# A change to a kernel

A Trainium2 kernel in Tile. Each change is traced through the code before it is run; then its result is given, and at the end why.

## The reference

~~~python
import jax, jax.numpy as jnp
from jax import lax
import numpy as np
D_MODEL = 1024
BATCH = 1
SEQ = 1024
DEPTH = 2
HEAD_DIM = 64
DSW_GROUPS = ((128, 1), (512, 4), (2048, 16))
DSW_HEADS_PER_GROUP = 4
DSW_HEADS = DSW_HEADS_PER_GROUP * len(DSW_GROUPS)
SB_HEADS = D_MODEL // (4 * HEAD_DIM)
W_A = DSW_HEADS * HEAD_DIM
W_B = SB_HEADS * HEAD_DIM
OUT_A = DSW_HEADS_PER_GROUP * HEAD_DIM
OUT_B = W_B
N_IN = 3 * W_A + 3 * W_B + 2 * D_MODEL
BLOCK = 128
D_FF = 2816
CONV_WIDTH = 3
RMS_EPS = 1e-6
kernel_name = "hybrid_dilated_stickbreaking_gated_block"
def rmsnorm(x, g):
    xf = x.astype(jnp.float32)
    y = xf * lax.rsqrt(jnp.mean(xf * xf, axis=-1, keepdims=True) + RMS_EPS)
    return (y * g.astype(jnp.float32)).astype(x.dtype)
def alibi_slopes(n):
    return jnp.asarray(2.0 ** (-8.0 * np.arange(1, n + 1) / n), dtype=jnp.float32)
def dilated_window_attention(q, k, v, slopes, window, dilation):
    B, S, H, hd = q.shape
    W = window // dilation
    L = S // dilation
    nb = -(-L // W)
    Lp = nb * W
    def to_sub(a):
        a = a.reshape(B, L, dilation, H, hd).transpose(0, 2, 3, 1, 4)
        return jnp.pad(a, ((0, 0), (0, 0), (0, 0), (0, Lp - L), (0, 0)))
    def windows(a):
        ap = jnp.pad(to_sub(a), ((0, 0), (0, 0), (0, 0), (W, 0), (0, 0))).reshape(B, dilation, H, nb + 1, W, hd)
        return jnp.concatenate([ap[:, :, :, :-1], ap[:, :, :, 1:]], axis=-2)
    qs = to_sub(q).reshape(B, dilation, H, nb, W, hd)
    kw = windows(k)
    vw = windows(v).astype(jnp.float32)
    scores = jnp.einsum('brhnqc,brhnkc->brhnqk', qs, kw).astype(jnp.float32) * (hd ** -0.5)
    qi = jnp.arange(W)[:, None]
    kj = jnp.arange(2 * W)[None, :]
    delta = qi + W - kj
    key_sub = (jnp.arange(nb) * W - W)[:, None, None] + kj[None]
    valid = (delta >= 0) & (delta <= W) & (key_sub >= 0)
    bias = -slopes[:, None, None, None] * (delta * dilation).astype(jnp.float32)
    scores = jnp.where(valid, scores + bias, -jnp.inf)
    mx = jnp.max(scores, axis=-1, keepdims=True)
    p = jnp.exp(scores - mx)
    den = jnp.sum(p, axis=-1, keepdims=True)
    o = jnp.einsum('brhnqk,brhnkc->brhnqc', p, vw) / den
    lse = (mx + jnp.log(den))[..., 0]
    o = o.reshape(B, dilation, H, Lp, hd)[:, :, :, :L].transpose(0, 3, 1, 2, 4).reshape(B, S, H, hd)
    lse = lse.reshape(B, dilation, H, Lp)[:, :, :, :L].transpose(0, 3, 1, 2).reshape(B, S, H)
    return o, lse
def dilated_mixture(q, k, v):
    B, S = q.shape[:2]
    slopes = alibi_slopes(DSW_HEADS)
    outs, lses = [], []
    for g, (window, dilation) in enumerate(DSW_GROUPS):
        hs = slice(g * DSW_HEADS_PER_GROUP, (g + 1) * DSW_HEADS_PER_GROUP)
        o, lse = dilated_window_attention(q[:, :, hs], k[:, :, hs], v[:, :, hs], slopes[hs], window, dilation)
        outs.append(o)
        lses.append(lse)
    alpha = jax.nn.softmax(jnp.stack(lses, axis=0), axis=0)
    o = jnp.sum(alpha[..., None] * jnp.stack(outs, axis=0), axis=0)
    return o.reshape(B, S, OUT_A).astype(q.dtype)
def stick_breaking_attention(q, k, v):
    B, S, H, hd = q.shape
    nq = S // BLOCK
    scale = hd ** -0.5
    qb = q.reshape(B, nq, BLOCK, H, hd).transpose(1, 0, 3, 2, 4)
    kt = k.transpose(0, 2, 1, 3)
    vt = v.transpose(0, 2, 1, 3).astype(jnp.float32)
    key_pos = jnp.arange(S)
    def block(args):
        q_blk, i = args
        z = jnp.einsum('bhqc,bhkc->bhqk', q_blk, kt).astype(jnp.float32) * scale
        qpos = i * BLOCK + jnp.arange(BLOCK)
        causal = key_pos[None, :] < qpos[:, None]
        log_stay = jnp.where(causal, jax.nn.log_sigmoid(-z), 0.0)
        later = lax.cumsum(log_stay, axis=3, reverse=True) - log_stay
        attn = jnp.where(causal, jnp.exp(jax.nn.log_sigmoid(z) + later), 0.0)
        return jnp.einsum('bhqk,bhkc->bhqc', attn, vt)
    o = lax.map(block, (qb, jnp.arange(nq)))
    return o.transpose(1, 0, 3, 2, 4).reshape(B, S, H * hd).astype(q.dtype)
def causal_depthwise_conv(a, w, b):
    S = a.shape[1]
    ap = jnp.pad(a, ((0, 0), (CONV_WIDTH - 1, 0), (0, 0)))
    y = b
    for i in range(CONV_WIDTH):
        y = y + ap[:, i:i + S] * w[i]
    return y
def setup_inputs(seed: int = 0) -> dict:
    key = jax.random.key(seed)
    ks = jax.random.split(key, 12)
    f32 = jnp.float32
    x = jax.random.normal(ks[0], (BATCH, SEQ, D_MODEL), f32)
    norm1 = 1.0 + 0.05 * jax.random.normal(ks[1], (DEPTH, D_MODEL), f32)
    w_in = jax.random.normal(ks[2], (DEPTH, D_MODEL, N_IN), f32) * D_MODEL ** -0.5
    b_gate = 0.01 * jax.random.normal(ks[3], (DEPTH, 2 * D_MODEL), f32)
    w_br = jax.random.normal(ks[4], (DEPTH, OUT_A + OUT_B, D_MODEL), f32) * OUT_A ** -0.5
    w_o = jax.random.normal(ks[5], (DEPTH, D_MODEL, D_MODEL), f32) * D_MODEL ** -0.5
    norm2 = 1.0 + 0.05 * jax.random.normal(ks[6], (DEPTH, D_MODEL), f32)
    w_up = jax.random.normal(ks[7], (DEPTH, D_MODEL, 2 * D_FF), f32) * D_MODEL ** -0.5
    conv_w = jax.random.normal(ks[8], (DEPTH, CONV_WIDTH, D_FF), f32) * CONV_WIDTH ** -0.5
    conv_b = 0.01 * jax.random.normal(ks[9], (DEPTH, D_FF), f32)
    w_down = jax.random.normal(ks[10], (DEPTH, D_FF, D_MODEL), f32) * D_FF ** -0.5
    norm_f = 1.0 + 0.05 * jax.random.normal(ks[11], (D_MODEL,), f32)
    return {"x": x, "norm1": norm1, "w_in": w_in, "b_gate": b_gate, "w_br": w_br, "w_o": w_o,
            "norm2": norm2, "w_up": w_up, "conv_w": conv_w, "conv_b": conv_b, "w_down": w_down,
            "norm_f": norm_f}
def reference(x, norm1, w_in, b_gate, w_br, w_o, norm2, w_up, conv_w, conv_b, w_down, norm_f):
    B, S, _ = x.shape
    splits = [W_A, 2 * W_A, 3 * W_A, 3 * W_A + W_B, 3 * W_A + 2 * W_B, 3 * W_A + 3 * W_B]
    for l in range(DEPTH):
        h = rmsnorm(x, norm1[l])
        proj = h @ w_in[l]
        qa, ka, va, qb, kb, vb, gate_pre = jnp.split(proj, splits, axis=-1)
        hd4 = lambda t, n: t.reshape(B, S, n, HEAD_DIM)
        o_a = dilated_mixture(hd4(qa, DSW_HEADS), hd4(ka, DSW_HEADS), hd4(va, DSW_HEADS))
        o_b = stick_breaking_attention(hd4(qb, SB_HEADS), hd4(kb, SB_HEADS), hd4(vb, SB_HEADS))
        gates = jax.nn.sigmoid(gate_pre + b_gate[l])
        g_a, g_b = gates[..., :D_MODEL], gates[..., D_MODEL:]
        merged = g_a * (o_a @ w_br[l, :OUT_A]) + g_b * (o_b @ w_br[l, OUT_A:])
        x = x + merged @ w_o[l]
        h2 = rmsnorm(x, norm2[l])
        up = h2 @ w_up[l]
        a, v = up[..., :D_FF], up[..., D_FF:]
        a = causal_depthwise_conv(a, conv_w[l], conv_b[l])
        x = x + (jax.nn.gelu(a, approximate=False) * v) @ w_down[l]
    return rmsnorm(x, norm_f)
_drawn_inputs = setup_inputs
def setup_inputs(seed=0):
    import zlib
    import numpy as np
    out = dict(_drawn_inputs(seed))
    spreads = {}
    factors = {'b_gate': 25.687, 'conv_b': 7.577}
    for name, (base, spread) in spreads.items():
        noise = np.random.default_rng([zlib.crc32(name.encode()), seed]).standard_normal(out[name].shape)
        drawn = base * np.exp(spread * noise) if base else spread * noise
        out[name] = __import__('jax').numpy.asarray(drawn.astype(out[name].dtype))
    for name, factor in factors.items():
        out[name] = (out[name] * factor).astype(out[name].dtype)
    return out
~~~

## The kernel

This version passes the check below. Parts that the changes do not touch are left out, as marked.

~~~python
from contextlib import nullcontext
import concourse.bass as bass
import concourse.tile as tile
from concourse import mybir
from concourse._compat import with_exitstack
from concourse.masks import make_identity
F32 = mybir.dt.float32
F32R = mybir.dt.float32r
I32 = mybir.dt.int32
BF16 = mybir.dt.bfloat16
AF = mybir.ActivationFunctionType
ALU = mybir.AluOpType
PSUM = bass.MemoryType.PSUM
DRAM = bass.MemoryType.DRAM
P = 128
T = 1024
D = 1024
KD = D // P
HF = 512
# ... lines 20 to 25 left out
SCALE = 0.125
# ... lines 27 to 33 left out
GROUPS = (2, 2, 3, 4)
# ... lines 35 to 37 left out
NO_SYNC = mybir.DependencyInfo(mybir.DependencyClass.NoSync, mybir.DependencyReason.DATA)
# ... lines 39 to 50 left out
AHEAD = 200
JOIN = 4
def f32(ap):
    return ap.bitcast(F32)
@with_exitstack
def trunk_kernel(ctx, tc, x, norm1, w_in, b_gate, w_br, w_o, norm2, w_up, conv_w, conv_b, w_down, norm_f, out, depth=None, probe=None):
# ... lines 57 to 60 left out
    cp = ctx.enter_context(tc.tile_pool(name="cp", bufs=1))
    sb = ctx.enter_context(tc.tile_pool(name="sb", bufs=1))
    ps = ctx.enter_context(tc.tile_pool(name="ps", bufs=2, space=PSUM))
    dr = ctx.enter_context(tc.tile_pool(name="dr", bufs=1, space=DRAM))
    ident = cp.tile([P, P], F32, name="ident")
    make_identity(nc, ident)
    ones = cp.tile([P, 1], F32, name="ones")
# ... lines 68 to 75 left out
    LAST = {}
    def masks():
# ... lines 78 to 86 left out
        one = dve.tensor_scalar(rem, rem, 3, None, ALU.bitwise_and)
        tc.add_manual_dep(one.ins, LAST["g0"], NO_SYNC, reason="in turn")
# ... lines 89 to 93 left out
    bg = cp.tile([P, 1, 16], F32, name="bg")
# ... lines 95 to 104 left out
    sq = [dr.tile([2, 2, 64, T], F32, name=f"sq{i}") for i in range(4)]
    sv = [dr.tile([P, n, KD, P], F32, name=f"sv{n}") for n in (4, 2, 2)]
    dn = [dr.tile([4, T], F32, name=f"dn{i}") for i in range(2)]
    def bank(tag, name):
        return ps.tile([P, 512], F32, tag=tag, name=name)
# ... lines 110 to 115 left out
    def split(hi, lo, src, turn=None, behind=None):
        one = act.copy(hi, src)
        if behind:
            tc.add_manual_dep(one.ins, behind[0], NO_SYNC, reason="behind")
        if turn == "is":
            LAST["act"] = one.ins.name
        elif turn == "waits" and "act" in LAST:
            tc.add_manual_dep(one.ins, LAST["act"], NO_SYNC, reason="in turn")
        two = dve.tensor_tensor(lo, src, f32(hi), ALU.subtract)
        if behind:
            tc.add_manual_dep(two.ins, behind[1], NO_SYNC, reason="behind")
# ... lines 127 to 129 left out
    def weights(src, cols, place=None, eng=None):
        per = 512 // cols
        got = []
        src = src.rearrange("(k p) n -> p k n", p=P)
        for r in range(0, KD, per):
            raw = sb.tile([P, per, cols], F32, tag="wr", bufs=NRAW, name="w_raw")
            nc.sync.dma_start(raw, src[:, r : r + per, :])
            if place:
                hi, lo = (x.rearrange("p (k c) -> p k c", c=cols)[:, r : r + per, :] for x in place)
            else:
                hi = sb.tile([P, per, cols], F32R, tag="wh", bufs=4, name="w_hi")
                lo = sb.tile([P, per, cols], F32R, tag="wl", bufs=4, name="w_lo")
# ... lines 142 to 148 left out
    def product(o, pairs, first=True, last=True, share=False):
# ... lines 150 to 184 left out
    class Dense:
# ... lines 186 to 212 left out
        def at(self, ahead, f):
            self.later.setdefault(self.count + ahead, []).append(f)
# ... lines 215 to 217 left out
        def fetch(self):
            def there(i):
# ... lines 220 to 294 left out
        def last(self, i):
# ... lines 296 to 305 left out
    def attend(dense, items):
        late = None
        for i, (name, first, rest, rate, make) in enumerate(items):
# ... lines 309 to 340 left out
            at = 0.0
            for j, f in enumerate(seq):
                if pending:
                    begin()
                    gap, at = max(1.0, (len(seq) - j) * 0.5 / max(1, len(nxt))), j
                if nxt and j >= at:
                    nxt.pop(0)()
                    at += gap
# ... lines 349 to 367 left out
    H = [[None, None], [None, None]]
    def h_part(n, k):
        return H[n][0][:, k, :], H[n][1][:, k, :]
    def new_h(n):
        H[n] = [
            sb.tile([P, KD, HF], F32R, tag=f"hh{n}", name=f"hh{n}"),
            sb.tile([P, KD, HF], F32R, tag=f"hl{n}", name=f"hl{n}"),
        ]
    X = [None, None]
    def xc(n, e, sub=slice(0, HF)):
        return X[n][e // 4][:, e % 4, sub]
    def x_move(n, out):
        for h in range(2):
            there = xs[n][:, 4 * h : 4 * h + 4, :]
            nc.sync.dma_start(*((there, X[n][h]) if out else (X[n][h], there)))
    def x_in(n, h):
        if h == 0:
            X[n] = [None, None]
# ... lines 386 to 398 stand in the diff
        x = xc(n, e, sub)
        act.mul(x, x, g1[:, 0, e : e + 1])
    def table(func, after):
        junk = sb.tile([P, 1], F32, tag="junk", name="junk")
        return act.activation(junk, after, func, bias=eps[:, 0:1], scale=0.0)
    S, B = {}, {}
    def kept_f32(n, e):
        i = e % 4
        if n == 0 or e < 2:
            if e % 2 == 0:
                B[n, e] = sb.tile([P, 2, HF], F32, **(dict(tag="ql", bufs=2) if n else dict(tag="p4", bufs=4)), name="b_f32")
# ... lines 410 to 412 left out
        else:
            B[n, e] = sb.tile([P, HF], F32, tag="bias", name="b_f32")
        return B[n, e]
    RAW = {}
    def raw_h(n):
        for k in range(2):
            x = quarter("h_raw") if n else big("h_raw").rearrange("p a (b c) -> p (a b) c", c=HF)
            RAW[n, k] = x
    def new_s(t):
        hi, lo = big("t_hi", F32R), big("t_lo", F32R)
        S[t] = [tuple(x.rearrange("p a (b c) -> p (a b) c", c=HF)[:, i, :] for x in (hi, lo)) for i in range(4)]
    def first_sum():
        new_s(3)
        for i in range(4):
            s3 = small("s3")
            dve.tensor_tensor(s3, B[0, 4 + i], B[0, i], ALU.subtract)
            split(*S[3][i], s3)
            yield
    def norm(n, gain, tag, then=None, keep=False, raw=False):
        acc = ACC[n]
        ss = sb.tile([P, 8], F32, tag="ss", bufs=2, name="ss")
        yield
        tot = bank(tag, "nrm_t")
        for c in range(4):
            pe.matmul(tot[:, c : c + 1], acc[:, c * P : (c + 1) * P], ones, start=True, stop=True, skip_group_check=True)
# ... lines 438 to 450 left out
        for e in range(KD):
            hf = kept_f32(n, e) if keep else RAW[n, e // 4][:, e % 4, :] if raw else small("hf")
            with tc.high_priority(offset=AHEAD) if keep and n else nullcontext():
                dve.scalar_tensor_tensor(hf, xc(n, e), gain[:, e : e + 1], rb, ALU.mult, ALU.mult)
                hi, lo = H[n][0][:, e, :], H[n][1][:, e, :]
                act.copy(hi, hf)
                LAST["h"] = dve.tensor_tensor(lo, hf, f32(hi), ALU.subtract).ins.name
            if e < KD - 1:
                yield
    R = {}
    def new_v(name):
        return [sb.tile([P, 4, 4, P], F32R, tag="ql", bufs=2, name=name) for _ in range(2)]
    def values_part(vt, w, ms):
        for m in ms:
            o = bank("ps", "v_ps")
            for j in range(2):
                t = 2 * m + j
                n, c = t // 4, t % 4
                tok = slice(c * P, (c + 1) * P)
                pairs = []
                for k in range(KD):
                    hh, hl = h_part(n, k)
                    pairs.append(((hh[:, tok], hl[:, tok]), w[k]))
# ... lines 474 to 479 left out
            two = dve.tensor_tensor(vv[:, :, :, 64:128], ov, f32(vv[:, :, :, 0:64]), ALU.subtract)
            LAST["head"] = one.ins.name, two.ins.name
            LAST["pair"] = one.ins.name
            if m % 2:
                LAST["sv"] = nc.sync.dma_start(sv[0][:, :, 2 * m - 2 : 2 * m + 2, :], f32(vt[m // 2])).ins.name
            yield
    def keep_kq(c, n, u, hi, lo):
        there = (sq if c else sk)[u // 2][:, :, :, n * HF : (n + 1) * HF]
        for x, src in enumerate((hi, lo)):
            nc.sync.dma_start(there[x].rearrange("s r t -> (s r) t"), f32(src))
    def in_parts(c, scale, hi, lo, x):
        if c:
            one = act.mul(hi, x, scale)
            two = dve.scalar_tensor_tensor(lo, x, scale, f32(hi), ALU.mult, ALU.subtract)
# ... lines 494 to 505 stand in the diff
    def head(l, dense=None):
        def place(n, name):
            x = [big(name, F32R) for _ in range(n)]
            return ([x[0][:, h, :] for h in range(2)] if n == 1 else [y.rearrange("p a b -> p (a b)") for y in x])
        wv = weights(w_in[l][:, OFF_VB : OFF_VB + 256], 256, place(2, "v_w")) if l else early.pop("wv")
# ... lines 511 to 521 left out
        for n in range(2):
            yield from kq_half(0, wk, n)
            yield from kq_half(1, wq, n)
            if n == 0 and not l:
                one = table(AF.Sigmoid, zero[:, 0:1])
                tc.add_manual_dep(one.ins, LAST["head"][0], NO_SYNC, reason="behind")
# ... lines 528 to 531 left out
    def scores(o, qt, ql, k):
        pe.matmul(o, qt, k, start=True, stop=False, skip_group_check=True)
        pe.matmul(o, ql, k, start=False, stop=True, skip_group_check=True)
    def parts(src, n, name):
        hi, lo = small(name + "h", F32R), small(name + "l", F32R)
        with tc.high_priority(offset=AHEAD):
            split(hi[:, :n], lo[:, :n], src[:, :n], "is")
        return hi, lo
    def fold(dst, o):
        n = o.shape[-1]
        tmp = small("fold")
        with tc.high_priority(offset=AHEAD):
            act.copy(tmp[0:64, :n], o[64:128, :])
            dve.tensor_tensor(dst, o[0:64, :], tmp[0:64, :n], ALU.add)
    SCANS = []
    def fetch_row(j):
        u, qp = j // 4, 3 - j % 4
        if j == 0:
# ... lines 550 to 552 left out
            tc.add_manual_dep(one.ins, LAST["again"], NO_SYNC, reason="behind")
# ... lines 554 to 563 left out
    def fetch_whole(v):
# ... lines 565 to 570 left out
        nc.sync.dma_start(f32(kv[:, 1, :]).rearrange("p (b c) -> p b c", c=P), sv[1 + v // 2][:, v % 2])
    def stick_item(dense, u, qp):
        q, k, v = R["slots"][:, qp], R["kv"][:, 0, :], R["kv"][:, 1, :]
        pr, s = divmod(u, 2)
        rows, st, shared, left = {}, {}, {}, []
        def score(a):
            L = P * (2 * qp + a + 1)
            bt = rows[a] = sb.tile([P, T], F32, tag="p4", bufs=4, name="beta")
            if a == 0:
                st[0] = sb.tile([P, 2, T], F32, tag="xa", bufs=4, name="stay")
            sv = st[0][:, a, :]
            for c1 in range(L, 0, -512):
# ... lines 583 to 586 left out
                with tc.high_priority(offset=AHEAD):
                    act.activation(bt[:, c0:c1], z[:, :w], AF.Sigmoid)
                    last = act.activation(sv[:, c0:c1], z[:, :w], AF.Sigmoid, scale=-1.0)
                    if (u, qp, a, c0) == (3, 0, 1, 0):
                        one = table(AF.Exp, zero[:, 0:1])
                        tc.add_manual_dep(one.ins, last.ins.name, NO_SYNC, reason="behind")
                    if c1 == L:
                        pool.affine_select(bt[:, L - P : L], bt[:, L - P : L], [[-1, P]], ALU.is_gt, 0.0, base=0, channel_multiplier=1)
                (SCANS if c1 == L else left).append((shared, bt, sv, c0, c1, L))
            if a:
                SCANS.extend(left)
                dense.rows += 1
                scans(2)
        def scans(most):
            while SCANS and most:
                most -= 1
                _, bt, sv, c0, c1, L = SCANS.pop(0)
                rev = sv[:, c0:c1][:, ::-1]
                if c1 == L:
                    one = dve.tensor_tensor_scan(rev, rev, over[:, HF - (c1 - c0) : HF][:, ::-1], 1.0, ALU.mult, ALU.max)
                else:
                    one = dve.tensor_tensor_scan(rev, rev, zero[:, 0:1].to_broadcast([P, c1 - c0]), sv[:, c1 : c1 + 1], ALU.mult, ALU.add)
                if "dve" in LAST:
# ... lines 610 to 616 stand in the diff
            tp = bank("t", "sb_t")
            todo = [(j, a) for j in range(2) for a in range(2) if kb + j <= 2 * qp + a]
            for c, (j, a) in enumerate(todo):
                pe.transpose(tp[:, c * P : c * P + P], rows[a][:, (kb + j) * P : (kb + j + 1) * P], ident)
            shared[kb] = parts(tp, len(todo) * P, "sb")
            scans(2)
        def apply(kb):
            first = kb == 2 * qp
            if first:
# ... lines 626 to 628 left out
            for j in range(2):
                c = P if first and j else 0
                for p in (0, 1):
                    pe.matmul(
# ... lines 633 to 635 left out
                        start=(first and j == 0 and p == 0),
                        stop=(kb == 0 and j == 1 and p == 1),
                        skip_group_check=True,
# ... lines 639 to 644 left out
        return sc, [(lambda kb=kb: turn(kb), lambda kb=kb: apply(kb)) for kb in range(2 * qp, -2, -2)]
    def near_item(dense, pr, s):
# ... lines 647 to 654 left out
        def score(m):
            if m == 0:
                shared["bias"] = sb.tile([P, 512], F32, tag="bias", name="bias0")
                dve.tensor_scalar(shared["bias"][:, 0:256], base0, SLOPES[slot], None, ALU.mult)
# ... lines 659 to 671 left out
                dve.tensor_tensor_reduce(pp, zz, shared["bias"][:, c:256], 1.0, 3e38, ALU.add, ALU.min, nm)
# ... lines 673 to 675 left out
        def turn(i, some):
# ... lines 677 to 684 left out
        def apply(i, some, n, first, last):
# ... lines 686 to 689 left out
            for kb, bs in some:
                c0, nb = (bs[0] - 4 * n) * P, len(bs) * P
                for p in (0, 1):
                    pe.matmul(
# ... lines 694 to 696 left out
                        start=(first and w == 0 and p == 0),
                        stop=(last and kb == some[-1][0] and p == 1),
                        skip_group_check=True,
                    )
                w += len(bs)
            if last:
                fold(on[64 * s : 64 * s + 64, pr, n * HF : (n + 1) * HF], o)
                if s == 1 and n == 1:
# ... lines 705 to 707 left out
                    with tc.high_priority(offset=AHEAD):
# ... lines 709 to 711 left out
        for n, sets in enumerate(
# ... lines 713 to 716 left out
        ):
            for i, some in enumerate(sets):
                micro.append(
                    (
                        lambda i=(n, i), some=some: turn(i, some),
# ... lines 722 to 724 left out
        return [lambda m=m: score(m) for m in range(4)], micro
    def tok_view(d):
        return d.rearrange("c (n j r) -> j c n r", n=2, r=4)
    def fetch_kq(i):
        if i < 2:
# ... lines 730 to 738 stand in the diff
    def far_item(dense, pr, s, r, share):
        i = 8 * pr + 4 * s + r
        slot = 2 * pr + s
        if s == 0 and r == 0:
            R["st1", pr] = sb.tile([P, 2, 2, 2, 4], F32, tag="st1", bufs=2, name="st1")
# ... lines 744 to 746 left out
        def score():
            if r == 0:
                bias = share["bias"] = sb.tile([P, 2, 256], F32, tag="bias", name="bias1")
                dve.tensor_scalar(bias[:, 0, :], base0, 4.0 * SLOPES[4 + slot], None, ALU.mult)
                dve.tensor_scalar(bias[:, 1, :], base2, 4.0 * SLOPES[8 + slot], None, ALU.mult)
            bias = share["bias"]
# ... lines 753 to 762 left out
            for n in range(2):
                flat = pt[:, 256:768] if n else pt[:, 0:256]
                if n:
                    zz, pp, bb = z1, flat, bias.rearrange("p g c -> p (g c)")
                else:
                    zz, pp, bb = z0[:, 0:256].rearrange("p (g c) -> p g c", g=2), flat.rearrange("p (g c) -> p g c", g=2), bias[:, :, P:256]
                nm = st[:, 0, s, n, r : r + 1]
                with tc.high_priority(offset=AHEAD):
                    LAST["red"] = dve.tensor_tensor_reduce(pp, zz, bb, 1.0, 3e38, ALU.add, ALU.min, nm).ins.name
                    act.activation(flat, flat, AF.Exp, bias=nm, scale=-1.0, accum_out=st[:, 1, s, n, r : r + 1])
            if (s, r) == (1, 3):
                factors(pr)
        def turn(g):
# ... lines 776 to 842 left out
    def yields(one):
        for k in ("red", "dve"):
            if k in LAST:
                tc.add_manual_dep(one.ins, LAST[k], NO_SYNC, reason="in turn")
    def piece(src, turn=None, behind=None):
        hi = sb.tile([P, 512], F32R, tag="wh", bufs=4, name="w_hi")
        lo = sb.tile([P, 512], F32R, tag="wl", bufs=4, name="w_lo")
# ... lines 850 to 859 left out
    def block_sums(dense, l):
        b12, b22, b11, b21 = (lambda i, n=n, k=k: RAW[n, k][:, i, :] for n in range(2) for k in range(2))
        room = {}
# ... lines 863 to 867 left out
        def behind(one, eng=1):
            tc.add_manual_dep(one.ins, LAST["head"][eng], NO_SYNC, reason="behind")
        def sum1(i):
            one = dve.tensor_tensor(free(1, i), b12(i), b11(i), ALU.subtract)
            behind(one)
            tc.add_manual_dep(one.ins, LAST["h"], NO_SYNC, reason="behind")
# ... lines 874 to 878 left out
        def in_two(t, i):
# ... lines 880 to 884 left out
            src = room[t, i] if t in (1, 3) else (b11 if t == 2 else b21)(i)
            split(*S[t][i], src, "waits", LAST["head"])
# ... lines 887 to 933 left out
        def begin():
            for i in range(4):
                dense.at(1 + i, lambda i=i: (sum4(i), in_two(3, i)))
                dense.at(6 + i, lambda i=i: in_two(4, i))
        return todo, begin
    def pair(dense, l, offs, tiled, put):
# ... lines 940 to 944 left out
        for c in range(2):
# ... lines 946 to 949 left out
            tc.add_manual_dep(one.ins, LAST["sv"], NO_SYNC, reason="behind")
        a11, a12, a21, a22 = (raw[:, i, :] for i in range(4))
        yield
        def after(one):
            tc.add_manual_dep(one.ins, LAST["pair"], NO_SYNC, reason="behind")
            return one
        yield
        w1 = piece(a11, None, [LAST["pair"]] * 2)
        yield
        yields(after(dve.tensor_tensor(a21, a21, a22, ALU.add)))
        w5 = piece(a21, "waits", [LAST["pair"]] * 2)
        yield
# ... lines 962 to 969 stand in the diff
        u1, u2 = u[:, HF:T], u[:, 0:HF]
        u5 = small("u5")
        pc, pa = bank("ps", "i_c"), bank("ps", "i_a")
        yield from seven(pa, w1, half(1, 0), True, True)
        yield
        with tc.high_priority(offset=AHEAD):
            act.copy(view(u1), grid(pa))
        w7 = piece(a21, "waits")
        yield from seven(pc, w5, S[1], True, True)
        yield
        with tc.high_priority(offset=AHEAD):
            act.copy(view(u5), grid(pc))
        w2 = piece(a12)
        yield from seven(pa, w6, S[2], False, True)
        with tc.high_priority(offset=AHEAD):
            act.copy(view(u2), grid(pa))
        w4 = piece(a22)
        dense.last(0)
        yield
        yield "turn"
        yield from seven(pc, w3, half(0, 1), False, True)
        with tc.high_priority(offset=AHEAD):
            LAST["pair"] = dve.tensor_tensor(view(u2), view(u2), grid(pc), ALU.add).ins.name
        put(0, 0, u2, a11)
        yield
        yield "turn"
        yield from seven(pa, w7, S[3], False, True)
        with tc.high_priority(offset=AHEAD):
            LAST["pair"] = dve.tensor_tensor(view(u5), view(u5), grid(pa), ALU.add).ins.name
        put(1, 0, u5, a21)
        dense.last(1)
        yield
        yield "turn"
        pb = bank("ps", "i_b")
        yield from seven(pb, w2, half(1, 1), True, True)
        with tc.high_priority(offset=AHEAD):
            LAST["pair"] = dve.tensor_tensor(view(u1), view(u1), grid(pb), ALU.add).ins.name
        put(0, 1, u1, a12)
        yield
        yield "turn"
        for word in seven(pa, w4, S[4], False, True):
            yield
            yield "turn"
        last = small("last")
        with tc.high_priority(offset=AHEAD):
            act.copy(view(last), grid(pa))
        put(1, 1, last)
        yield
# ... lines 1018 to 1026 stand in the diff
            if (c, n) == (1, 1):
                dense.done.add(f"{g}{pr}")
        return pair(dense, l, (OFF_KA + off, OFF_QA + off), True, put)
    def pair_near(dense, l, u):
        offs = (OFF_KA + 64 * u - 256, OFF_QA + 64 * u - 256) if u > 3 else (OFF_KB + 64 * u, OFF_QB + 64 * u)
        def put(c, n, x, room=None):
            hi = room.bitcast(F32R) if room is not None else small("kq_h", F32R)
            lo = x.bitcast(F32R)
            in_parts(c, -SCALE if u > 3 else SCALE, hi, lo, x)
            keep_kq(c, n, u, hi, lo)
# ... lines 1037 to 1039 left out
    def pair_v(dense, l, g):
        def turn(c, n, f):
# ... lines 1042 to 1047 left out
            with tc.high_priority(offset=AHEAD):
                act.copy(wv[:, :, :, 0:64], tw)
                dve.tensor_tensor(wv[:, :, :, 64:128], tw, f32(wv[:, :, :, 0:64]), ALU.subtract)
            if g:
                there = tv[c][:, :, :, g - 1, n * P : (n + 1) * P].rearrange("h r p c -> p (h r) c")
                nc.sync.dma_start(there, f32(vv).rearrange("p h r c -> p (h r) c"))
            else:
                nc.sync.dma_start(sv[1 + c][:, :, 4 * n : 4 * n + 4, :], f32(vv))
            if (c, n) == (1, 1):
                dense.done |= {f"v{g}"} if g else {f"V{u}" for u in range(4, 8)}
        def put(c, n, x, room=None):
            dense.at(4 + c + 2 * n, lambda: turn(c, n, x))
        off = OFF_VA + 256 * g
        return pair(dense, l, (off, off + P), g > 0, put)
    def pair_gate(dense, l, e):
        def put(c, n, x, room=None):
# ... lines 1064 to 1073 left out
    def mixer(l, pending):
        R.clear()
        vectors = setup(l)
        dense = Dense()
        gates = [pair_gate(dense, l, e) for e in range(KD)]
        dense.seven = gates[EARLY:]
        dense.main = [
            *((None, set(), f, True) for f in (pair_near(dense, l, 2), *gates[:EARLY], pair_v(dense, l, 0), pair_near(dense, l, 4), pair_near(dense, l, 6))),
            *((None, set(), f, True) for f in (pair_v(dense, l, 1), pair_kq(dense, l, 1, 0), pair_kq(dense, l, 2, 0))),
            *((None, set(), f, True) for f in (pair_v(dense, l, 2), pair_kq(dense, l, 1, 1), pair_kq(dense, l, 2, 1))),
        ]
        dense.side, dense.begin = block_sums(dense, l)
# ... lines 1086 to 1116 left out
        for j in range(16):
            items.append((f"B{j}", [f"FB{j // 4 * 4 + 3}"], [], RATE[3 - j % 4], lambda j=j: stick_item(dense, j // 4, 3 - j % 4)))
        for v in range(4):
            items.append((f"N{v // 2}{v % 2}", [f"FN{v}"], [], RATE_N, lambda v=v: near_item(dense, v // 2, v % 2)))
        for pr in range(2):
            share = {}
            for i in range(8):
                if i % 4 == 0:
                    share = {}
                items.append((f"T{pr}{i}", [f"F{8 * pr + i}"], [], RATE_T, lambda pr=pr, i=i, share=share: far_item(dense, pr, i // 4, i % 4, share)))
# ... lines 1127 to 1133 left out
        def in_two(nm, halves=range(2)):
            src = R["ob" if nm == "b" else "on"]
            if nm not in oh:
                oh[nm] = big("oh_" + nm, F32R), big("ol_" + nm, F32R)
            hi, lo = oh[nm]
            for n in halves:
                for c in range(2):
                    sl = slice(n * HF, (n + 1) * HF)
                    one = split(hi[:, c, sl], lo[:, c, sl], src[:, c, sl])
                    if nm == "b" and n:
                        yields(one)
        branches()
        todo = [(n, e0 + i) for e0 in range(0, KD, 2) for n in range(2) for i in range(2)]
        gts, wbs, late = {}, [], []
        def gate_load(i):
            if i < len(todo):
                n, e = todo[i]
                gt = gts[i] = sb.tile([P, 2, HF], F32, tag="p4", bufs=4, name="gin")
                nc.sync.dma_start(gt, gs[e, n])
        def gate_on(i):
# ... lines 1154 to 1160 stand in the diff
        def branch_in(i):
            if i < len(todo):
                e, wb = todo[i][1], big("br_w", F32R)
                raw = sb.tile([P, 4, 256], F32, tag="wr", bufs=NRAW, name="br_raw")
                nc.sync.dma_start(raw, w_br[l].rearrange("(k p) n -> p k n", p=P)[:, :, e * P : (e + 2) * P])
                parts_ = [[wb[:, h, 512 * q : 512 * q + 512].rearrange("p (k n) -> p k n", k=2) for h in range(2)] for q in range(2)]
                for q in (1, 0):
                    split(*parts_[q], raw[:, 2 * q : 2 * q + 2, :])
                wbs.append(parts_)
        def merged(n, e, m):
            act.copy(H[n][0][:, e, :], m)
            pool.tensor_tensor(H[n][1][:, e, :], m, f32(H[n][0][:, e, :]), ALU.subtract)
        wo = [wo_chunk(l, n, e) for n in range(2) for e in range(KD)]
# ... lines 1174 to 1176 left out
        dense.hooks = [lambda: in_two("b", [0]), lambda: branch_in(0)]
# ... lines 1178 to 1182 left out
        order = [(i, ab) for ab in (1, 0) for i in range(AHEAD_B)]
        order += [(i, ab) for i in range(AHEAD_B, len(todo)) for ab in range(2)]
        seen = {}
        for i, ab in order:
            n, e = todo[i]
            sl = slice(n * HF, (n + 1) * HF)
# ... lines 1189 to 1195 left out
            gt = gts[i]
            ec = slice((e % 2) * P, (e % 2 + 1) * P)
            o = bank("s" if ab and i < 2 else (("ps", "s"), ("t", "o"))[ab][i // 2 % 2], "br_ps")
            (wh, wl), (xh, xl) = wb[ab], oh["ab"[ab]]
# ... lines 1200 to 1224 left out
    def ffn(l, pending, final):
        C, due, now = {}, {}, [0, 0]
        def at(ahead, f):
            due.setdefault(now[0] + ahead, []).append(f)
# ... lines 1229 to 1237 left out
        def conv(j, u):
            tap, bias = taps(j)
# ... lines 1240 to 1247 left out
        def conv_half(j, n, o, halo):
            tap, bias = taps(j)
# ... lines 1250 to 1352 left out
        def up(j):
            def src(vv):
# ... lines 1355 to 1358 left out
            a11, a12, a21, a22 = (raw[:, i, :] for i in range(4))
# ... lines 1360 to 1420 left out
        def down(box):
# ... lines 1422 to 1424 left out
            at = [sum(GROUPS[:g]) for g in range(len(GROUPS))]
# ... lines 1426 to 1449 left out
            def prep_one(s, v, i):
                g, k = flat[v]
                a11, a12, a21, a22 = raws[g, i]
                if k == 0:
                    temps[i] = small("wd_s")
                    dve.tensor_tensor(temps[i], a11, a21, ALU.subtract)
                    src = a11
                elif k == 1:
                    dve.tensor_tensor(a21, a21, a22, ALU.add)
                    dve.tensor_tensor(a11, a21, a11, ALU.subtract)
                    src = a11
                elif k == 6:
                    dve.tensor_tensor(a11, a12, a11, ALU.subtract)
                    src = a11
                else:
                    src = {2: temps[i], 3: a22, 4: a12, 5: a21}[k]
# ... lines 1466 to 1473 left out
            def prep(s, most=3):
                while state["w"] < min(s + most, count):
# ... lines 1476 to 1479 left out
                    room = 4 - used.count("w") + (4 - used.count("p4") if g else 0)
# ... lines 1481 to 1517 left out
            for s, (g, k) in enumerate(flat):
# ... lines 1519 to 1545 left out
                for e in range(4):
                    for _ in product_of(s, e):
                        pass
                    if s >= count - 4:
                        norm_add(0, e + 4 * into[k][1], s == count - 4 and e == 0)
# ... lines 1551 to 1560 left out
        units.append(down(box))
# ... lines 1562 to 1570 left out
    def enter(l):
        def go(rest):
            x_move(0, True)
            heads[l] = [head(l)]
            next(heads[l][0])
            def second():
                for k in (5, 6):
                    for e in range(4):
                        yield from rest(k, e)
                        norm_add(1, e + 4 * (k == 5), k == 5 and e == 0)
            drive(norm(0, g1[:, 0, :], "t", raw=True), second(), SECOND, 3)
            x_move(1, True)
            return norm(1, g1[:, 0, :], "s", AF.Sigmoid, raw=True)
        return go
    def leave(rest):
# ... lines 1586 to 1596 stand in the diff
            tp = bank(tag, "y_t")
            for d in range(4):
                pe.transpose(tp[:, d * P : (d + 1) * P], xc(n, 4 * d2 + d, slice(c * P, (c + 1) * P)), ident)
            return n, c, d2, tp
        def out_part(n, c, d2, tp):
            y, d = ys[n][:, c, d2 * HF : (d2 + 1) * HF], slice(d2 * HF, (d2 + 1) * HF)
            f = fs[:, 4 * n + c : 4 * n + c + 1]
            if (c + d2) % 2:
                dve.tensor_scalar(y, tp, f, None, ALU.mult)
            else:
                act.mul(y, tp, f)
            t0 = n * HF + c * P
            nc.sync.dma_start(yout[t0 : t0 + P, d], y)
        def first_half():
            factor(0, range(4))
            yield
            for c in range(4):
                for d2 in range(2):
                    yield
                    out_part(*turned(0, c, d2))
        def features():
            for e in range(4):
# ... lines 1619 to 1629 stand in the diff
            for g in gens:
                yield from g
        drive(first_half(), both(features(), tokens(slice(0, 256))), 1.0, 3)
        last = tokens(slice(256, 512))
        next(last)
        some = [turned(1, 0, d2) for d2 in range(2)]
        next(last)
        factor(1, (0, 1))
        for t in some:
            out_part(*t)
        next(last)
        next(last)
# ... lines 1642 to 1648 stand in the diff
    def first():
        g_raw = sb.tile([KD, P], F32, tag="ot", name="g_raw")
        nc.scalar.dma_start(g_raw, norm1[0].rearrange("(c p) -> c p", p=P))
        gb = [bank("o", "gb") for _ in range(2)]
        warm = sb.tile([P, 8], F32, tag="ss", bufs=2, name="warm")
        act.activation(warm[:, 0:1], eps, AF.Sqrt)
        xr, rest, tps, parts, factor, raw_t, part = {}, {}, {}, {}, {}, {}, {}
# ... lines 1656 to 1663 left out
        def weights_hi(r):
            hi = sb.tile([P, 2, 256], F32R, tag="wh", bufs=4, name="w_hi")
            lo = sb.tile([P, 2, 256], F32R, tag="wl", bufs=4, name="w_lo")
            act.copy(hi, raw[:, r : r + 2, :])
            wv.extend((hi[:, i, :], lo[:, i, :]) for i in range(2))
            parts[r] = hi, lo
        def weights_lo(r, eng=dve):
            hi, lo = parts[r]
            one = eng.tensor_tensor(lo, raw[:, r : r + 2, :], f32(hi), ALU.subtract)
            if eng is pool:
                LAST["pool"] = one.ins.name
        def turned(src, tag):
            got = [bank(tag, "x_t") for _ in range(2)]
            for k in range(KD):
                pe.transpose(got[k // 4][:, (k % 4) * P : (k % 4 + 1) * P], src[:, k * P : (k + 1) * P], ident)
            return [tp.rearrange("p (e t) -> p e t", e=4) for tp in got]
        def scaled(i):
            if i in (0, 2):
                rest["pair"] = big("xsq")
            sq = rest[i] = rest["pair"][:, i % 2, :] if i < 4 else sb.tile([P, T], F32, tag="ot", name="xsq")
            ss = factor[i] = sb.tile([P, 8], F32, tag="ss", bufs=2, name="ss")
            with tc.high_priority(offset=AHEAD):
                act.activation(sq, xr[i], AF.Square, accum_out=ss[:, 0:1])
                act.activation(ss[:, 1:2], ss[:, 0:1], AF.Sqrt, bias=eps[:, 0:1], scale=1.0 / D)
                one = dve.reciprocal(ss[:, 2:3], ss[:, 1:2])
            if i == 0:
                tc.add_manual_dep(one.ins, LAST["base"], NO_SYNC, reason="in turn")
# ... lines 1691 to 1723 left out
        def again(k):
            t = slice(0, 3 * P)
            for e in range(4 * k, 4 * k + 4):
                hi, lo = (f32(y[:, e, t]) for y in H[0])
                one = pool.tensor_tensor(RAW[0, k][:, e - 4 * k, t], hi, lo, ALU.add)
                tc.add_manual_dep(one.ins, LAST["pools"][1 + 2 * k], NO_SYNC, reason="behind")
# ... lines 1730 to 1795 left out
    def setup(l):
# ... lines 1797 to 1800 left out
        for i, (dst, src) in enumerate(todo):
# ... lines 1802 to 1805 left out
        at = [sum(rows[:i]) for i in range(len(rows) + 1)]
        for i, n in enumerate(rows):
            pe.transpose(pt[:, at[i] : at[i + 1]], raw[:n, i, :], ident[:n, :n])
        for i, (dst, src) in enumerate(todo):
# ... lines 1810 to 1817 left out
def kernel(**inputs):
# ... lines 1819 to 1823 left out
    for name in _INS:
        a = np.ascontiguousarray(inputs[name])
        arrays[f"in_{name}_dram"] = a
        args.append(nc.dram_tensor(f"in_{name}_dram", a.shape, mybir.dt.from_np(a.dtype), kind="ExternalInput").ap())
    args.append(nc.dram_tensor("out_0_dram", (1, T, D), F32, kind="ExternalOutput").ap())
# ... lines 1829 to 1832 left out
~~~

## The check

Each version is built for the chip and then run in the instruction-level simulator with its race detector on. The run must end, and the outputs must be finite and agree with the reference within bounds. A version can fail by a data race, a semaphore race, a deadlock, NaN or inf, wrong values, a read of memory that it has not written, or a refusal by the build. The simulator fills memory that was never written with NaN and refuses most reads of bytes that still belong to an earlier tile. Tile gives a tile its slot at its first write; tiles of one tag take their slots in the order in which the code first writes them, while other ready work may be reordered; a deadlock over slots is found when the kernel is built.

## Change 1, to the kernel above

~~~diff
--- before.py
+++ after.py
@@ -386,13 +386,15 @@
         X[n][h] = quarter(f"x{n}")
         nc.sync.dma_start(X[n][h], xs[n][:, 4 * h : 4 * h + 4, :])
     ACC = [None, None]
-    def norm_add(n, e, first=False, sub=slice(0, HF)):
+    def norm_add(n, e, first=False, sub=slice(0, HF), last=False):
         if first:
             ACC[n] = sb.tile([P, HF], F32, tag="ql", bufs=2, name="nrm")
         acc = ACC[n]
         acc = acc[:, sub]
         sq = acc if first else small("sq")[:, sub]
         act.activation(sq, xc(n, e, sub), AF.Square)
+        if last:
+            return sq
         if not first:
             dve.tensor_tensor(acc, acc, sq, ALU.add)
     def gain_in(n, e, sub=slice(0, HF)):
@@ -494,12 +496,12 @@
         else:
             one = act.copy(hi, x)
             two = dve.tensor_tensor(lo, x, f32(hi), ALU.subtract)
-        return one.ins.name, two.ins.name
+        return one.ins, two.ins
     def kq_half(c, w, n):
         o = bank("ps", "kq_ps"[c:])
         yield from product(o, [(w[k], h_part(n, k)) for k in range(KD)])
         hi, lo = small("kq_h", F32R), small("kq_l", F32R)
-        LAST["head"] = in_parts(c, SCALE, hi, lo, o)
+        LAST["head"] = [x.name for x in in_parts(c, SCALE, hi, lo, o)]
         LAST["pair"] = LAST["head"][0]
         keep_kq(c, n, 0, hi, lo)
         yield
@@ -610,7 +612,7 @@
                     tc.add_manual_dep(one.ins, LAST["dve"], NO_SYNC, reason="in turn")
                 k0, k1 = max(0, c0 - 1), c1 - 1
                 with tc.high_priority(offset=AHEAD):
-                    dve.tensor_tensor(bt[:, k0:k1], bt[:, k0:k1], sv[:, k0 + 1 : k1 + 1], ALU.mult)
+                    LAST["mult"] = dve.tensor_tensor(bt[:, k0:k1], bt[:, k0:k1], sv[:, k0 + 1 : k1 + 1], ALU.mult).ins.name
         def turn(kb):
             while any(x[0] is shared and x[4] > kb * P for x in SCANS):
                 scans(1)
@@ -730,9 +732,10 @@
             t = R["kq", i] = sb.tile([P, 2, 3, 256], F32R, tag="xa", bufs=4, name="t_kq")
             pool.memset(f32(t[64:128, :, 2, :]), 0.0)
         t, there = R["kq", i % 2], tk[i // 8][i // 4 % 2, :, i % 4]
-        nc.sync.dma_start(f32(t[0:64]), there[:, :, 1:4, :])
-        for g in range(2):
-            nc.sync.dma_start(f32(t[64:128, g, 0:2, :]), there[:, g, 0:3:2, :])
+        with tc.high_priority(offset=AHEAD):
+            nc.sync.dma_start(f32(t[0:64]), there[:, :, 1:4, :])
+            for g in range(2):
+                nc.sync.dma_start(f32(t[64:128, g, 0:2, :]), there[:, g, 0:3:2, :])
     def fetch_v(i):
         t = R["v", i] = R["slots"][:, i % 4]
         nc.sync.dma_start(f32(t), tv[i // 8][i // 4 % 2, i % 4])
@@ -962,8 +965,11 @@
         yields(after(dve.tensor_tensor(a11, a21, a11, ALU.subtract)))
         w6 = piece(a11, None, [LAST["pair"]] * 2)
         yield
-        yields(after(dve.tensor_tensor(a21, a22, a11, ALU.subtract)))
-        yields(after(dve.tensor_tensor(a11, a12, a11, ALU.subtract)))
+        for dst, src in ((a21, a22), (a11, a12)):
+            one = after(dve.tensor_tensor(dst, src, a11, ALU.subtract))
+            if "mult" in LAST:
+                tc.add_manual_dep(one.ins, LAST["mult"], NO_SYNC, reason="behind")
+            yields(one)
         yield
         w3 = piece(a11, "waits")
         u = sb.tile([P, T], F32, tag="wr", bufs=NRAW, name="u")
@@ -1018,9 +1024,17 @@
     def pair_kq(dense, l, g, pr):
         off = 256 * g + P * pr
         def put(c, n, x, room=None):
+            if (c, n) == (1, 1):
+                dense.at(2, lambda: store(c, n, x, room))
+            else:
+                store(c, n, x, room)
+        def store(c, n, x, room):
             hi = room.bitcast(F32R) if room is not None else small("kq_h", F32R)
             hv, lv, xv = (t.rearrange("p (r j) -> p r j", r=4) for t in (hi, x.bitcast(F32R), x))
-            in_parts(c, -SCALE, hv, lv, xv)
+            names = in_parts(c, -SCALE, hv, lv, xv)
+            if (c, n) == (1, 1) and "act" in LAST:
+                for one, there in zip(names, (LAST["act"], LAST["dve"])):
+                    tc.add_manual_dep(one, there, NO_SYNC, reason="in turn")
             for src, kind in ((hv, 1 + c), (lv, 3 * c)):
                 there = tk[pr][:, :, :, g - 1, kind, n * P : (n + 1) * P]
                 nc.sync.dma_start(there.rearrange("s p r j -> (s p) r j"), f32(src))
@@ -1154,7 +1168,9 @@
             if i < len(todo):
                 n, e = todo[i]
                 for ab in range(2):
-                    act.activation(gts[i][:, ab, :], gts[i][:, ab, :], AF.Sigmoid, bias=bg[:, 0, ab * KD + e : ab * KD + e + 1])
+                    one = act.activation(gts[i][:, ab, :], gts[i][:, ab, :], AF.Sigmoid, bias=bg[:, 0, ab * KD + e : ab * KD + e + 1])
+                    if i == 0:
+                        tc.add_manual_dep(one.ins, LAST["act"], NO_SYNC, reason="behind")
         def gate_in(i):
             gate_load(i)
             gate_on(i)
@@ -1586,11 +1602,13 @@
         ss = sb.tile([P, 8], F32, tag="ss", bufs=2, name="ss")
         fs = sb.tile([P, 8], F32, tag="ss", bufs=2, name="fs")
         ys = [sb.tile([P, 4, D], F32, tag=tag, name="y") for tag in ("hh0", "hl0")]
-        def factor(n, cs, tag="t"):
+        def factor(n, cs, tag="t", more=None):
             tot = bank(tag, "nrm_t")
             a, b = 4 * n + cs[0], 4 * n + cs[-1] + 1
             for c in cs:
-                pe.matmul(tot[:, c : c + 1], ACC[n][:, c * P : (c + 1) * P], ones, start=True, stop=True, skip_group_check=True)
+                pe.matmul(tot[:, c : c + 1], ACC[n][:, c * P : (c + 1) * P], ones, start=(c == cs[0] or more is None), stop=more is None, skip_group_check=True)
+            for i, c in enumerate(cs if more is not None else ()):
+                pe.matmul(tot[:, c : c + 1], more[:, i * P : (i + 1) * P], ones, start=False, stop=True, skip_group_check=True)
             act.activation(ss[:, a:b], tot[:, cs[0] : cs[-1] + 1], AF.Sqrt, bias=eps[:, 0:1], scale=1.0 / D)
             dve.reciprocal(fs[:, a:b], ss[:, a:b])
         def turned(n, c, d2, tag="o"):
@@ -1619,11 +1637,12 @@
                 yield from rest(5, e)
                 norm_add(1, 4 + e, e == 0)
                 gain_in(1, 4 + e)
+        left = []
         def tokens(sub):
             for e in range(4):
                 for _ in rest(6, e, sub):
                     pass
-                norm_add(1, e, False, sub)
+                left.append(norm_add(1, e, False, sub, last=e == 3 and sub.stop == HF))
                 gain_in(1, e, sub)
                 yield
         def both(*gens):
@@ -1642,7 +1661,7 @@
         for d2 in range(2):
             out_part(*turned(1, 1, d2))
         some = [turned(1, c, 1, "t") for c in (2, 3)]
-        factor(1, (2, 3), "ps")
+        factor(1, (2, 3), "ps", left[-1])
         some += [turned(1, 2, 0, "ps"), turned(1, 3, 0, "s")]
         for t in some:
             out_part(*t)
~~~

### Trace

1. The diff, in order.
- `norm_add`: new `last`; returns the square tile (the tag behind `small`) and skips the add into `ACC[n]`.
- `in_parts` returns instructions; `kq_half` turns them into names.
- `scans` records `LAST["mult"]`.
- `fetch_kq`: three DMAs into `t` (tag `xa`) at high priority.
- `pair`: two DVE subtractions gain an edge to `LAST["mult"]`.
- `pair_kq`: the (1,1) store is delayed by `dense.at(2, ...)`, with edges to `LAST["act"]` and `LAST["dve"]`.
- `gate_on`: for `i == 0`, an edge to `LAST["act"]`.
- `factor`: optional `more`, with changed start/stop flags on one bank. `tokens` collects results in `left`; the last call uses tag `ps` and `left[-1]`.

2. `left[-1]`: which tile is it? `tokens(slice(0, 256))` has `sub.stop` 256, so `last` is false on all four trips and four `None` entries go in. `tokens(slice(256, 512))` is advanced by four printed `next(last)` calls: e=0, 1, 2 append `None`, and e=3 has `sub.stop == HF` and appends `sq`. The fourth `next` stands before `factor(1, (2, 3), "ps", left[-1])`, so `left[-1]` is that `sq`. It is `small("sq")[:, 256:512]`, 256 wide, fully written by `act.activation(sq, ..., AF.Square)`. `more[:, i * P : (i + 1) * P]` for i=0,1 reads columns 0:128 and 128:256 of the slice, exactly the written bytes.

3. Is the sum complete? For tokens 256:512 `ACC[1]` holds `rest(5)`'s four squares plus e=0..2 of `rest(6)`; the missing square is the one in `more`. For i=0, c=2 the slice matches `ACC[1][:, 256:384]`; for i=1, c=3 it matches 384:512. The calls for (0, 1) and for `factor(0, range(4))` pass no `more`, so start and stop are True there as before.

4. PSUM flags. With `more`, c=2 has start=True, stop=False; c=3 has start=False; then both columns get a start=False matmul. Does c=3 add onto stale data? The Trainium skill's PSUM page says a `first_mm` matmul clears bits over the whole 2 KiB bank in the quadrants it writes. The stationary operand has 128 columns, so all four quadrants are cleared. Column 3 therefore finds clear bits and overwrites, and both `more` matmuls add to bits just set. Had c=3 also started, it would have cleared column 2's bits and column 2 would have lost its partial sum; the expression `start=(c == cs[0] or more is None)` prevents that. The TensorE page has matmuls complete in program order. `near_item` relies on the same one-start-per-bank form, with `start=(first and w == 0 and p == 0)` and later columns unstarted. The Sqrt reads columns 2:4 alone, both written.

5. Lifetime of `sq`: after the fourth `next`, the printed lines run `gain_in`, transposes and `out_part`; none asks for a `small`. Operands are fp32 in SBUF, legal for the PE. This place is sound.

6. `in_parts` returning instructions: `kq_half` makes a list of names, and `LAST["head"][0]` and `behind[1]` index it correctly. `pair_near` discards the result. In `pair_kq`, `add_manual_dep(one, there, ...)` gets an instruction and a name, the types that `one.ins` and `LAST[...]` supply elsewhere.

7. New names. `LAST["mult"]` is guarded by `"mult" in LAST`. `LAST["act"]` is set by `split(..., "is")`, and the store tests for it. `LAST["dve"]` is used there without its own test; its writer lies in left-out lines, and the tail of `split` (127-129), which would hold the DVE counterpart, is not printed. `gate_on(0)` reads `LAST["act"]` untested; `parts` runs in every `turn` of the attention items, and where `gate_on(0)` is called from is not printed. No printed line shows either key absent.

8. Edges and engines. The `mult` edge joins two DVE instructions. The store's edges pair `act.mul` with an ACT copy and a DVE instruction with `LAST["dve"]`. `gate_on` joins two ACT instructions. Each of these NoSync edges stays on one engine. Every target is a name recorded earlier in the trace, so the edges point backward and cannot form a cycle by themselves.

9. Can the deferred store deadlock on slots? For (1,1), `put(1, 1, last)` has no room, so `store` takes a `small("kq_h")` while `last`, itself a `small`, waits two counts longer. Smalls written in between (from `parts`, `fold`) take their slots in code order; if every slot of the tag were held before `store` and none but that of `last` could come free, the next small would need `last` released, and its reader would come later. The depth of `small` is left out. `pair_v` holds the same `last` until `dense.at(4 + c + 2 * n, ...)`, 7 counts for (1,1), in the same queue among similar items. A hold of 2 is shorter, though it takes an additional small at its end.

10. Can the store be lost or be read too early? The `dense.done.add(f"{g}{pr}")` test sits inside `store`, after the DMAs, so the gate moves with it. `pair_kq(dense, l, 2, 1)` is last in `dense.main`; does the count still advance by 2 afterwards? `dense.seven = gates[EARLY:]` remains as work, but the stepping lines are left out. `c`, `n`, `x`, `room` are parameters of `put`, so the lambda binds the right values.

11. `fetch_kq` at high priority: `t` is reused for i and i+2, so the DMAs must wait for the readers of the earlier contents, and for the store of `tk`, a DRAM tile written earlier in the trace. Tile tracks both, and priority only reorders ready work. The memset covers `[64:128, :, 2, :]`; the DMAs cover `[0:64]` and `[64:128, g, 0:2]`, which are disjoint. The memset stays first in code for i < 2, so the order of `xa` is unchanged.

12. Weighing: the sharpest new access is the two-column accumulation in `factor`, closed by the bank-wide clear of c=2's start. The remaining risk is the delayed store (slots, or a count that stops), a possible deadlock, and after it an absent key at build. No printed line leads to either, so a pass is expected.

Verdict before the run: it passes the check (chance of passing: 82 in 100).

### Result

The version passed the check. It also gave the right result on a Trainium2 chip.

## Why change 1 passed

A near version gave wrong values:

~~~text
output 0 (1, 1024, 1024): relative error 6.539e-01 (under 2e-2 is asked for); farthest at (0, 836, 553): 13.45944595336914 for 4.308023929595947
~~~

From that version to this one:

~~~diff
--- before.py
+++ after.py
@@ -1607,5 +1607,5 @@
             a, b = 4 * n + cs[0], 4 * n + cs[-1] + 1
             for c in cs:
-                pe.matmul(tot[:, c : c + 1], ACC[n][:, c * P : (c + 1) * P], ones, start=True, stop=more is None, skip_group_check=True)
+                pe.matmul(tot[:, c : c + 1], ACC[n][:, c * P : (c + 1) * P], ones, start=(c == cs[0] or more is None), stop=more is None, skip_group_check=True)
             for i, c in enumerate(cs if more is not None else ()):
                 pe.matmul(tot[:, c : c + 1], more[:, i * P : (i + 1) * P], ones, start=False, stop=True, skip_group_check=True)
~~~

The easiest place to break is the two-column sum in `factor`. With `more` given, columns c=2 and c=3 of one bank `tot` stay open together (`stop=more is None` is False), and a later matmul with `start=False` must add the last square to each.

The rule is from the Trainium skill's PSUM page: a starting matmul clears the written bits, not the data, over the whole 2 KiB bank in the quadrants it writes; a matmul without start adds where the bit is set and overwrites where it is clear. The stationary slice has 128 columns, so all four quadrants are cleared.

`start=(c == cs[0] or more is None)` lets only c=2 start. Column 3 then finds clear bits and overwrites, and both `more` matmuls add.

The near version had `start=True` on both. Column 3's start cleared column 2's bits, so column 2's `more` matmul overwrote the sum of eight feature blocks' first seven with the eighth alone. Column 3 still added correctly. The message fits: token 836 is 512+324, and 324 lies in 256:384, so c=2. Its value is 13.459/4.308, about 3.12 times too large, near √8 ≈ 2.83, as expected when one square block of eight is left. Scaling 128 of 1024 tokens by 2.83 gives a relative error of about 0.65, against the reported 0.6539.

The trace in hindsight. Step 4 decided it: it names the bank-wide clear and states that a start on c=3 would have cost column 2 its partial sum, which is what the near version's run shows. Steps 2 and 3 supply the rest, that `left[-1]` is the e=3 square and that its two 128-column slices match c=2 and c=3.



Steps 7, 9 and 10 rested on left-out lines: the writer of `LAST["dve"]`, the `turn` bodies other than the stick item's, the depth of `small`, and the stepping of `dense.at`. The pass settles those doubts for this build and simulation: no absent key, no slot deadlock, and wrong values from a lost store did not appear. The right result on the chip is reported separately.

To carry over. When a change leaves several column sums in the same quadrants of one PSUM bank open for a later `start=False` matmul, check that none of the matmuls in those quadrants but the first starts, because a start clears the bits of every column in the quadrants it writes.
